# A change to a kernel

A Trainium2 kernel in Tile for eight cores. Each change is traced through the code before it is run; then its result is given, and at the end why.

## The inputs

From the reference program:

~~~python
D_MODEL = 1024
BATCH = 1
SEQ = 2048
DEPTH = 1
CTX_LEN = 256
GRID_W = 64
W_LRU = D_MODEL // 2
W_POOL = D_MODEL // 4
W_CONF = D_MODEL // 4
W_MIX = W_LRU + W_POOL + W_CONF
LRU_HEADS = 8
LRU_HD = W_LRU // LRU_HEADS
LRU_CONV = 4
LRU_C = 8.0
POOL_WINDOWS = (2, 4, 8, 16)
POOL_GROUPS = len(POOL_WINDOWS)
POOL_GD = W_POOL // POOL_GROUPS
CONF_K = 31
IN_WIDTHS = (W_LRU, W_LRU, W_POOL, W_POOL, W_CONF, W_CONF, W_CONF)
N_IN = sum(IN_WIDTHS)
IN_SPLITS = tuple(int(v) for v in np.cumsum(IN_WIDTHS)[:-1])
EPS = 1e-6
LN_EPS = 1e-5
kernel_name = "hybrid_lru_pool_conformer_dit"
~~~

The reference program's inputs, by name, type and shape, before any split over the cores:

~~~text
x: bfloat16 [1, 2048, 1024]
c: bfloat16 [1, 1024]
ctx: bfloat16 [1, 256, 1024]
c_ctx: bfloat16 [1024]
w_mod: bfloat16 [1, 1024, 3072]
b_mod: bfloat16 [1, 3072]
g_pre: bfloat16 [1, 1024]
w_in: bfloat16 [1, 1024, 2304]
lru_conv_w: bfloat16 [1, 4, 512]
lru_conv_b: bfloat16 [1, 512]
lru_wa: bfloat16 [1, 2, 8, 64, 64]
lru_ba: bfloat16 [1, 2, 512]
lru_wx: bfloat16 [1, 2, 8, 64, 64]
lru_bx: bfloat16 [1, 2, 512]
lru_lambda: bfloat16 [1, 2, 512]
pool_w: bfloat16 [1, 4, 64, 64]
pool_scale: bfloat16 [1, 256]
conf_dw: bfloat16 [1, 31, 256]
conf_dw_b: bfloat16 [1, 256]
conf_ln_g: bfloat16 [1, 256]
conf_ln_b: bfloat16 [1, 256]
conf_pw: bfloat16 [1, 256, 256]
w_out: bfloat16 [1, 1024, 1024]
g_post: bfloat16 [1, 1024]
~~~

## The kernel

This version passes the check below. Parts that the changes do not touch are left out, as marked.

~~~python
import numpy as np
import concourse.bass as bass
import concourse.tile as tile
from concourse import mybir
from concourse.libnrt import (
    PhysicalAddress,
    get_dma_mask_from_physical,
    logical_to_physical_core_id,
)
BF = mybir.dt.bfloat16
F32 = mybir.dt.float32
ACT = mybir.ActivationFunctionType
ALU = mybir.AluOpType
X = mybir.AxisListType.X
GROUPS = [list(range(8))]
def input_shard_spec():
    return {}
def _pos_table():
    def enc(p):
        omega = 1.0 / (10000.0 ** (np.arange(256, dtype=np.float32) / np.float32(256)))
        ang = p[:, None].astype(np.float32) * omega[None, :].astype(np.float32)
        return np.concatenate([np.sin(ang), np.cos(ang)], axis=-1)
    row = np.repeat(np.arange(32), 64)
    col = np.tile(np.arange(64), 32)
    return np.concatenate([enc(row), enc(col)], axis=-1).astype(np.float32)
def _pos_halo_table():
    pos = _pos_table()
    t = np.zeros((8, 32, 1024), np.float32)
    for pid in range(8):
        left = ((pid + 7) % 8) * 256 + 240
        right = ((pid + 1) % 8) * 256
        t[pid, 0:16] = pos[left : left + 16]
        t[pid, 16:32] = pos[right : right + 16]
    return t
NMASK = 128
NC_COLS = 2 + 3 * NMASK + 32
def _edge_table():
    t = np.ones((8, 128, 68), np.float32)
    t[0, :, 0:16] = 0.0
    t[7, :, 16:32] = 0.0
    t[0, :, 32:34] = 0.0
    t[7, :, 66:67] = 0.0
    for pid in range(8):
        t[pid, 0:67, 67] = t[pid, 0, 0:67]
    return t
def _core_table():
    t = np.zeros((8, 128, NC_COLS), np.float32)
    for pid in range(8):
        t[pid, :, 0] = 0.0 if pid == 0 else 1.0
        t[pid, :, 1] = 0.0 if pid == 7 else 1.0
        mA = np.ones((8, 2, 8), np.float32)
        nA = np.zeros((8, 2, 8), np.float32)
        mH = np.ones((8, 2, 8), np.float32)
        for u in range(8):
            if u < 4:
# ... lines 56 to 64 left out
        t[pid, :, 2 : 2 + 128] = mA.reshape(-1)
        t[pid, :, 130:258] = nA.reshape(-1)
        t[pid, :, 258:386] = mH.reshape(-1)
        for pt in range(2):
            for half in range(2):
                w = (2, 4, 8, 16)[2 * pt + half]
                ps = slice(64 * half, 64 * half + 64)
                for e in range(2):
                    for i in range(8):
# ... lines 74 to 76 left out
                        t[pid, ps, 386 + pt * 16 + e * 8 + i] = w / cnt
    return t
def kernel(tc, ins, outs):
# ... lines 80 to 91 left out
    con_np[:, 128:160] = np.tile(np.eye(32), (4, 1))
# ... lines 93 to 96 left out
    for pt in range(2):
# ... lines 98 to 100 left out
    x, ctx = ins["x"], ins["ctx"]
    ET = mybir.EngineType
    with ExitStack() as es:
        sb = es.enter_context(tc.sbuf_pool(name="sb", bufs=1))
        wk = es.enter_context(tc.sbuf_pool(name="wk", bufs=2))
        pa_ = es.enter_context(tc.psum_pool(name="pa", bufs=4))
        pg_ = es.enter_context(tc.psum_pool(name="pg", bufs=4))
        es.enter_context(tc.manual_schedule(engines={ET.PE, ET.Activation, ET.DVE, ET.Pool, ET.SP}))
        def bank(pool, name, dt=F32):
            n = 512 if dt == F32 else 1024
            return pool.tile([128, n], dt, tag="a" if pool is pa_ else "g", name=name)
        every = sb.tile([128, 8, 4], F32, name="every")
        mine = sb.tile([128, 4], F32, name="mine")
        rows_t = [sb.tile([128, 128], BF, name="rows%d" % i) for i in range(3)]
        for i in range(3):
            nc.vector.memset(rows_t[i][:], 0.0)
        xin = sb.tile([128, 3, 1024], BF, name="xin")
        pos = sb.tile([128, 2, 512], BF, name="pos")
        posc = sb.tile([128, 512], BF, name="posc")
        posh = sb.tile([128, 1024], BF, name="posh")
        xn = sb.tile([128, 3, 1024], BF, name="xn")
        epst = sb.tile([128, 1], F32, name="epst")
        nc.vector.memset(epst[:], 1e-6)
        dum = sb.tile([128, 1], F32, name="dum")
        off = {}
        def rows(key, eng, name, ap, n):
            c0 = off.get(key, 0)
            eng.dma_start(out=rows_t[key][c0 : c0 + n, :], in_=ap)
            off[name] = (key, c0)
            off[key] = c0 + n
        c_sb = sb.tile([128, 2, 8], BF, name="c_sb")
# ... lines 132 to 134 left out
        con = sb.tile([128, 416], BF, name="con")
        ident = con[:, 0:128]
        pid = nc.sync.partition_id()
        r0 = pid * 256
        wmod_r = ins["w_mod"][0].rearrange("(p k) n -> p k n", k=8)
        wmod = sb.tile([128, 8, 384], BF, tag="wmod", name="wmod")
# ... lines 141 to 145 left out
        cth = sb.tile([128, 2, 8], F32, name="cth")
        nc.scalar.activation(out=cth[:], in_=c_sb[:], func=ACT.Tanh, scale=0.5)
        pida = nc.scalar.partition_id()
        prva = nc.s_assert_within((pida + 7) % 8, 0, 7)
        nxta = nc.s_assert_within((pida + 1) % 8, 0, 7)
        nc.scalar.dma_start(out=xin[0:16, 2, :], in_=x[0, bass.ds(prva * 256 + 240, 16), :])
        nc.scalar.dma_start(out=xin[16:32, 2, :], in_=x[0, bass.ds(nxta * 256, 16), :])
        nc.sync.dma_start(out=posh[0:32, :], in_=posh_d[bass.ds(pid, 1), :, :].rearrange("o p n -> p (o n)"))
        nc.sync.dma_start(out=xin[:, 1, :], in_=x[0, bass.ds(r0 + 128, 128), :])
        nc.scalar.dma_start(out=xin[34:66, 2, :], in_=ctx[0, bass.ds(pida * 32, 32), :])
        prv = nc.s_assert_within((pid + 7) % 8, 0, 7)
        nxt = nc.s_assert_within((pid + 1) % 8, 0, 7)
        nc.sync.dma_start(out=xin[32:34, 2, :], in_=ctx[0, bass.ds(prv * 32 + 30, 2), :])
        nc.sync.dma_start(out=xin[66:67, 2, :], in_=ctx[0, bass.ds(nxt * 32, 1), :])
        edge = sb.tile([128, 68], F32, name="edge")
# ... lines 161 to 168 left out
        dwr = ins["conf_dw"][0]
        for s_ in range(4):
            n = 64 if s_ < 3 else 56
            nc.gpsimd.dma_start(out=rows_t[1][0:n, 32 * s_ : 32 * s_ + 32], in_=dwr[s_:31:4, :].rearrange("m (g c) -> m g c", c=32))
        cc = es.enter_context(ExitStack())
        col = tc.collective(replica_groups=GROUPS, shared_outs=[every[:]], sems=1)
        cc0 = cc.enter_context(col)
        w_in = sb.tile([128, 8, 2304], BF, tag="w_in", name="w_in")
        w_in_r = ins["w_in"][0].rearrange("(k p) n -> p k n", p=128)
        def load_w(c0, c1, k0=0, k1=8):
            nc.sync.dma_start(out=w_in[:, k0:k1, c0:c1], in_=w_in_r[:, k0:k1, c0:c1])
        load_w(0, 512, 0, 2)
        zeros = sb.tile([128, 256], BF, name="zeros")
        nc.vector.memset(zeros[:], 0.0)
        oneb = sb.tile([128, 128], BF, name="oneb")
        nc.vector.memset(oneb[:], 1.0)
        gw = sb.tile([128, 2, 2, 4, 128], BF, name="gw")
        nc.vector.memset(gw[:], 0.0)
        plw = sb.tile([128, 2, 128], BF, name="plw")
        nc.vector.memset(plw[:], 0.0)
        mexp = sb.tile([128, 3], F32, name="mexp")
        nc.vector.memset(mexp[:], -0.5)
        onef = sb.tile([128, 128], F32, name="onef")
        nc.vector.memset(onef[:], 1.0)
        mcol = sb.tile([128, 1], BF, name="mcol")
        nc.vector.memset(mcol[:], 1.0 / 256)
        csl = sb.tile([128, 2, 8], F32, name="csl")
        nc.vector.scalar_tensor_tensor(out=csl[:], in0=cth[:], scalar=1.0, in1=c_sb[:], op0=ALU.add, op1=ALU.mult)
        cs = sb.tile([128, 8, 2], BF, name="cs")
        nc.vector.tensor_scalar(out=cs[:].rearrange("p k v -> p v k"), in0=csl[:], scalar1=0.5, scalar2=None, op0=ALU.mult)
        pm = bank(pa_, "pm")
        vec = [sb.tile([128, 128], F32, name="vec%d" % i) for i in range(3)]
        vps = bank(pa_, "vps", BF)
        wps = bank(pa_, "wps")
        def warm(n):
            for _ in range(n):
                nc.tensor.matmul(wps[:, 0:256], lhsT=oneb[:], rhs=zeros[:], start=True, stop=True)
# ... lines 206 to 209 left out
        for i in range(2):
            nc.tensor.transpose(vps[:, i * 128 : i * 128 + 128], rows_t[i][:], ident)
        xp = xin
        ss = sb.tile([128, 4], F32, name="ss")
        sq = sb.tile([128, 1024], BF, name="sq")
        def addpos(t, h):
            sl = slice(512 * h, 512 * h + 512)
            nc.vector.tensor_tensor(out=xp[:, t, sl], in0=xin[:, t, sl], in1=posc[:] if h else pos[:, t, :], op=ALU.add)
        def V(name, n, i=0):
            key, c0 = off[name]
            return vec[key][:, c0 + i : c0 + i + n]
        ms = sb.tile([128, 3], F32, name="ms")
        rstd = sb.tile([128, 3], F32, name="rstd")
        def rms(t, n=128):
            nc.vector.tensor_scalar(out=ms[0:n, t : t + 1], in0=ss[0:n, t : t + 1], scalar1=1.0 / 1024, scalar2=1e-6, op0=ALU.mult, op1=ALU.add)
            nc.gpsimd.tensor_tensor(out=rstd[0:n, t : t + 1], in0=ms[0:n, t : t + 1], in1=mexp[0:n, t : t + 1], op=ALU.pow)
        def xnorm(t, n=128):
            nc.vector.tensor_scalar(out=xn[0:n, t, :], in0=xp[0:n, t, :], scalar1=rstd[0:n, t : t + 1], scalar2=None, op0=ALU.mult)
        def dsquare(t, sl, acc, n=128):
            nc.vector.scalar_tensor_tensor(out=sqd[0:n, sl], in0=xp[0:n, t, sl], scalar=1.0, in1=xp[0:n, t, sl], op0=ALU.mult, op1=ALU.mult, accum_out=acc)
        sqd = sb.tile([128, 1024], BF, name="sqd")
        addpos(0, 0)
        addpos(0, 1)
        dsquare(0, slice(0, 1024), ss[:, 0:1])
        rms(0)
# ... lines 235 to 237 left out
        nc.vector.tensor_tensor(out=xp[0:32, 2, :], in0=xin[0:32, 2, :], in1=posh[0:32, :], op=ALU.add)
        nc.scalar.activation(out=sq[0:67, :], in_=xp[0:67, 2, :], func=ACT.Square, accum_out=ss[0:67, 2:3])
# ... lines 240 to 243 left out
        xnorm(0)
        rms(2, 67)
        nc.vector.tensor_tensor(out=ss[:, 1:2], in0=ss[:, 1:2], in1=ss[:, 3:4], op=ALU.add)
        rms(1)
        nc.vector.tensor_copy(out=vec[0][:], in_=vps[:, 0:128])
        nc.vector.tensor_tensor(out=rstd[0:67, 2:3], in0=rstd[0:67, 2:3], in1=edge[0:67, 67:68], op=ALU.mult)
        xnorm(2, 67)
        xnorm(1)
        nc.vector.tensor_copy(out=vec[1][:], in_=vps[:, 128:256])
        lab = sb.tile([128, 8], F32, name="lab")
        nc.vector.tensor_scalar(out=lab[:], in0=V("lam", 8), scalar1=-1.0, scalar2=None, op0=ALU.mult)
        nab = sb.tile([128, 8], F32, name="nab")
        nc.vector.tensor_tensor(out=nab[:], in0=lab[:], in1=V("lam", 8), op=ALU.min)
        hb = sb.tile([128, 16], F32, name="hb")
        nc.vector.tensor_scalar(out=hb[:], in0=V("ba", 16), scalar1=0.5, scalar2=None, op0=ALU.mult)
        cc0.wait_inc(cc0.sems[0], 16, acquire=[every[:]])
        cc.close()
        mod = sb.tile([128, 2, 16], F32, name="mod")
        gs = sb.tile([128, 2, 8], F32, name="gs")
        ev = every[:].rearrange("p r (j v) -> p v (r j)", v=2)
        nc.vector.tensor_tensor(out=mod[:], in0=ev, in1=V("b_mod", 16).unsqueeze(1).broadcast_to([128, 2, 16]), op=ALU.add)
        nc.vector.scalar_tensor_tensor(out=gs[:], in0=mod[:, :, 8:16], scalar=1.0, in1=V("g_pre", 8).unsqueeze(1).broadcast_to([128, 2, 8]), op0=ALU.add, op1=ALU.mult)
# ... lines 266 to 277 left out
        core = sb.tile([128, NC_COLS], F32, name="core")
# ... lines 279 to 291 left out
        winv = sb.tile([128, 2], F32, name="winv")
        nc.sync.dma_start(out=winv[:], in_=winv_d[:, :])
        cpw = sb.tile([128, 2, 256], BF, name="cpw")
        nc.sync.dma_start(out=cpw[:], in_=ins["conf_pw"][0].rearrange("(k p) n -> p k n", p=128))
        w_out = sb.tile([128, 8, 1024], BF, name="w_out")
# ... lines 297 to 299 left out
        sp = sb.tile([128, 8], F32, name="sp")
        sp2 = sb.tile([128, 8], F32, name="sp2")
        hsh = sb.tile([128, 8, 67], F32, name="hsh")
# ... lines 303 to 306 left out
        diag = sb.tile([128, 16, 128], BF, name="diag")
# ... lines 308 to 310 left out
        w4d = sb.tile([128, 64, 32], BF, name="w4d")
        nc.gpsimd.tensor_tensor(
            out=w4d[:], in0=vec[1][:, 0:64].unsqueeze(2).broadcast_to([128, 64, 32]),
            in1=con[:, 128:160].unsqueeze(1).broadcast_to([128, 64, 32]), op=ALU.mult)
        NT = 323
        hx = sb.tile([128, 8, NT], BF, name="hx")
        tps = [bank(pg_, "tp", BF) for _ in range(2)]
        tph = bank(pg_, "tph", BF)
        def transposes(t):
            for k in range(8):
                o = (k % 4) * 256 + t * 128
                nc.tensor.transpose(tps[k // 4][:, o : o + 128], xn[:, t, k * 128 : k * 128 + 128], ident)
# ... lines 323 to 329 left out
        htmp = sb.tile([128, 8, 67], F32, name="htmp")
# ... lines 331 to 341 left out
        lex = sb.tile([128, 8], F32, name="lex")
        nc.scalar.activation(out=lex[:], in_=nab[:], func=ACT.Exp)
        lln = sb.tile([128, 8], F32, name="lln")
        nc.scalar.activation(out=lln[:], in_=lex[:], func=ACT.Ln, bias=1.0)
        nc.scalar.activation(out=dum[:], in_=epst[:], func=ACT.Tanh)
        def inproj(ct, lo, hi, name, pool=None):
            ps = bank(pool or pa_, name)
            for k in range(8):
                nc.tensor.matmul(ps[:, 0 : hi - lo], lhsT=w_in[:, k, ct * 128 : ct * 128 + 128], rhs=hx[:, k, lo:hi], start=(k == 0), stop=(k == 7))
            return ps
        hs = sb.tile([128, 8, 288], BF, name="hs")
        pk = sb.tile([128, 33], F32, name="pk")
        xc = [sb.tile([128, 288], BF, name="xc%d" % j) for j in range(4)]
        aa = [sb.tile([128, 2, 288], F32, name="aa%d" % j) for j in range(4)]
        t2 = [sb.tile([128, 2, 288], BF, name="t2%d" % j) for j in range(4)]
        vsl, cps_, tris = {}, {}, {}
        def vin(j):
            ps = inproj(j, 14, 323, "vin")
            vs = wk.tile([128, 310], BF, name="vs")
            nc.vector.tensor_copy(out=vs[:, 0:309], in_=ps[:, 0:309])
            vsl[j] = vs
        def conv(j):
            vs = vsl[j]
            cp = bank(pa_, "cp")
            for seg0, n, o in ((0, 256, 0), (274, 32, 256)):
                for tap in range(4):
                    nc.tensor.matmul(cp[:, o : o + n], lhsT=diag[:, tap * 4 + j, :], rhs=vs[:, seg0 + tap : seg0 + tap + n], start=(tap == 0), stop=(tap == 3))
            nc.vector.tensor_scalar(out=xc[j][:], in0=cp[:, 0:288], scalar1=V("conv_b", 1, j), scalar2=None, op0=ALU.add)
        def gates(j):
            y = wk.tile([128, 2, 288], F32, name="y")
            ti = wk.tile([128, 2, 288], BF, name="ti")
            for d in range(2):
# ... lines 374 to 378 left out
                tr = wk.tile([128, 288], F32, name="tr", bufs=4)
# ... lines 380 to 383 left out
        def expo(j):
            y, _ = tris[j]
            nc.scalar.activation(out=aa[j][:], in_=y[:], func=ACT.Exp, scale=-2.0)
            nc.scalar.activation(out=t2[j][:], in_=y[:], func=ACT.Tanh)
        def dseg(d, lo, hi):
            return slice(lo, hi) if d == 0 else slice(hi - 1, lo - 1 if lo > 0 else None, -1)
        ixs = [sb.tile([128, 2, 288], BF, name="ix%d" % j) for j in range(4)]
        cx = ixs
        def ixm(j):
            nc.vector.scalar_tensor_tensor(out=ixs[j][:], in0=tris[j][1][:], scalar=1.0, in1=xc[j][:].unsqueeze(1).broadcast_to([128, 2, 288]), op0=ALU.add, op1=ALU.mult)
        def cxm(j):
            nc.vector.scalar_tensor_tensor(out=cx[j][:], in0=aa[j][:], scalar=1.0, in1=ixs[j][:], op0=ALU.add, op1=ALU.mult)
        def aprod(j):
            nc.vector.tensor_reduce(out=pk[:, 8 + j : 3 + j : -4], in_=aa[j][:, :, 0:256], axis=X, op=ALU.mult)
            nc.vector.tensor_reduce(out=pk[:, j : 13 + j : 12], in_=aa[j][:, :, 256:288], axis=X, op=ALU.mult)
        zc = sb.tile([128, 2, 288], BF, name="zc")
        cgp, cvp, cth2 = {}, {}, {}
        def conf_g(t):
            cgp[t] = inproj(14 + t, 0, 288, "cg")
        def conf_tanh(t):
            cth2[t] = sb.tile([128, 288], BF, name="cth2_%d" % t)
            nc.scalar.activation(out=cth2[t][:], in_=cgp[t][:, 0:288], func=ACT.Tanh, scale=0.5)
        def conf_v(t):
            cvp[t] = inproj(12 + t, 0, 288, "cv")
        def conf_z(t):
            nc.vector.scalar_tensor_tensor(out=zc[:, t, :], in0=cth2[t][:], scalar=1.0, in1=cvp[t][:, 0:288], op0=ALU.add, op1=ALU.mult)
        vp = sb.tile([128, 2, 288], F32, name="vp")
        def pool_in(t):
            ps = inproj(8 + t, 0, 288, "pv")
            nc.vector.tensor_copy(out=vp[:, t, :], in_=ps[:, 0:288])
        accs = {}
        def window(t):
            acc = sb.tile([128, 288], F32, name="pacc%d" % t)
            s2 = sb.tile([128, 288], F32, tag="s2", name="s2")
            nc.gpsimd.tensor_tensor(out=s2[:, 1:288], in0=vp[:, t, 0:287], in1=vp[:, t, 1:288], op=ALU.add)
            s4 = sb.tile([128, 288], F32, tag="s4", name="s4")
# ... lines 420 to 422 left out
            else:
                s8 = sb.tile([128, 288], F32, name="s8")
                nc.gpsimd.tensor_tensor(out=s8[:, 4:285], in0=s4[:, 2:283], in1=s4[:, 6:287], op=ALU.add)
                s16 = sb.tile([128, 288], F32, name="s16")
# ... lines 427 to 431 left out
            for e, c0 in ((0, 16), (1, 264)):
                nc.gpsimd.tensor_tensor(out=acc[:, c0 : c0 + 8], in0=acc[:, c0 : c0 + 8], in1=core[:, 386 + t * 16 + e * 8 : 386 + t * 16 + e * 8 + 8], op=ALU.mult)
            accs[t] = acc
        Gm = sb.tile([128, 8], F32, name="Gm")
        G = sb.tile([128, 8], F32, name="G")
        gds = sb.tile([128, 8, 128], BF, name="gds")
        Gb = sb.tile([128, 1024], BF, name="Gb")
        def gate_rows():
            nc.vector.tensor_tensor(out=Gm[:], in0=rx[:, :, 32], in1=V("b_mod", 8, 16), op=ALU.add)
            nc.vector.tensor_tensor(out=G[:], in0=Gm[:], in1=V("g_post", 8), op=ALU.mult)
            nc.gpsimd.tensor_tensor(out=gds[:], in0=ident.unsqueeze(1).broadcast_to([128, 8, 128]), in1=G[:].unsqueeze(2).broadcast_to([128, 8, 128]), op=ALU.mult)
        def gate_rows2():
            for h in range(2):
                gbp = bank(pg_, "gbps")
                for q in range(4):
                    nc.tensor.matmul(gbp[:, q * 128 : q * 128 + 128], lhsT=oneb[:], rhs=gds[:, h * 4 + q, :], start=True, stop=True)
                nc.scalar.copy(out=Gb[:, h * 512 : h * 512 + 512], in_=gbp[:])
# ... lines 449 to 494 left out
        def gate_in(m, ct):
            gps[m] = inproj(ct, 16, 272, "gps")
        def silu_gate(m):
            nc.scalar.activation(out=S[:, m, :], in_=gps[m][:, 0:256], func=ACT.Silu)
        def local(j):
            b = cx[j]
            nc.vector.tensor_tensor(out=b[:], in0=cx[j][:], in1=sr[j][:], op=ALU.mult)
            for d in range(2):
                for lo, hi in ((0, 256), (256, 288)):
                    sl = dseg(d, lo, hi)
                    nc.vector.tensor_tensor_scan(out=hs[:, 2 * j + d, sl], data0=aa[j][:, d, sl], data1=b[:, d, sl], initial=0.0, op0=ALU.mult, op1=ALU.add)
        pmg = bank(pg_, "pmg")
        for k in range(8):
            nc.tensor.matmul(pmg[:, 0:1], lhsT=wmod[:, k, 256:384], rhs=cs[:, k, 0:1], start=(k == 0), stop=(k == 7))
        vps2 = bank(pg_, "vps2", BF)
        nc.tensor.transpose(vps2[:, 0:128], rows_t[2][:], ident)
        nc.vector.tensor_copy(out=vec[2][:], in_=vps2[:, 0:128])
        nc.vector.tensor_copy(out=pk[:, 32:33], in_=pmg[:, 0:1])
        S = sb.tile([128, 8, 256], BF, tag="S", name="S")
        gate_in(4, 10)
        gate_in(5, 11)
        gate_in(0, 4)
        gate_in(1, 5)
        z4 = sb.tile([128, 8, 284], BF, name="z4")
        for g in range(8):
# ... lines 520 to 524 left out
        local(0)
        local(1)
        local(2)
        local(3)
        for d, sl in ((0, slice(287, 254, -32)), (1, slice(0, 257, 256))):
            nc.vector.tensor_copy(out=pk[:, 16:32].rearrange("p (k d j) -> p d j k", k=2, d=2)[:, d], in_=hs[:, d:8:2, sl])
        rx = sb.tile([128, 8, 33], F32, name="rx")
        with tc.collective(replica_groups=GROUPS, shared_outs=[rx[:]], sems=1) as cc:
            cc.remote_dma_broadcast_einops(rx[:], pk[:], remote_sem=cc.sems[0], repeat="R p f -> S p R f")
            cc.wait_inc(cc.sems[0], 16, acquire=[rx[:]])
        silu_gate(4)
        silu_gate(5)
        silu_gate(0)
        silu_gate(1)
# ... lines 539 to 546 left out
        yc = sb.tile([128, 2, 256], BF, name="yc")
# ... lines 548 to 558 left out
        csq = sb.tile([128, 2, 256], BF, name="csq")
        cen = sb.tile([128, 2, 256], BF, name="cen")
# ... lines 561 to 565 left out
        dds, pls = [], []
        for t in range(2):
            dd = sb.tile([128, 256], BF, name="dd%d" % t)
            nc.vector.scalar_tensor_tensor(out=dd[:], in0=accs[t][:, 16:272], scalar=winv[:, t : t + 1], in1=vp[:, t, 16:272], op0=ALU.mult, op1=ALU.subtract)
            dds.append(dd)
        gate_in(6, 16)
# ... lines 572 to 575 left out
        for t in range(2):
            ps = bank(pg_, "plps")
            nc.tensor.matmul(ps[:, 0:256], lhsT=plw[:, t, :], rhs=dds[t][:], start=True, stop=True)
            pls.append(ps)
# ... lines 580 to 582 left out
        var = sb.tile([128, 2], F32, name="var")
        nc.vector.tensor_scalar(out=var[:], in0=vps_[:, 0:2], scalar1=1e-5, scalar2=None, op0=ALU.add)
        rs = sb.tile([128, 2], F32, name="rs")
        nc.gpsimd.tensor_tensor(out=rs[:], in0=var[:], in1=mexp[:, 0:2], op=ALU.pow)
        z = sb.tile([128, 8, 256], BF, name="z")
        for t in range(2):
            nc.vector.scalar_tensor_tensor(out=z[:, 4 + t, :], in0=pls[t][:, 0:256], scalar=V("pool_scale", 1, t), in1=S[:, 4 + t, :], op0=ALU.mult, op1=ALU.mult)
        rd = wk.tile([128, 2, 128], F32, name="rd")
# ... lines 591 to 595 left out
        ops = {}
        def oproj(t, h, m, first=False, last=False):
            if first:
                ops[t, h] = bank(pa_, "ops")
            nc.tensor.matmul(ops[t, h][:], lhsT=z[:, m, t * 128 : t * 128 + 128], rhs=w_out[:, m, h * 512 : h * 512 + 512], start=first, stop=last)
        for t in range(2):
            for h in range(2):
                oproj(t, h, 4, first=True)
                oproj(t, h, 5)
        rxv = rx[:, :, 0:32].rearrange("p r (a k u) -> p a u k r", a=2, k=2)
        cA = sb.tile([128, 8, 2, 8], F32, name="cA")
        cH = sb.tile([128, 8, 2, 8], F32, name="cH")
        msk = lambda i: core[:, 2 + 128 * i : 130 + 128 * i].rearrange("p (u k r) -> p u k r", u=8, k=2)
        nc.vector.tensor_tensor(out=cA[:], in0=rxv[:, 0], in1=msk(0), op=ALU.mult)
        nc.vector.tensor_tensor(out=cH[:], in0=rxv[:, 1], in1=msk(2), op=ALU.mult)
        nc.vector.tensor_tensor(out=cA[:], in0=cA[:], in1=msk(1), op=ALU.add)
        hin = sb.tile([128, 128], F32, name="hin")
        cAf = cA[:].rearrange("p u k r -> p (u k r)")
        cHf = cH[:].rearrange("p u k r -> p (u k r)")
        gate_rows()
        nc.vector.tensor_tensor_scan(out=hin[:, 0:64], data0=cAf[:, 0:64], data1=cHf[:, 0:64], initial=0.0, op0=ALU.mult, op1=ALU.add)
        nc.vector.tensor_tensor_scan(out=hin[:, 127:63:-1], data0=cAf[:, 127:63:-1], data1=cHf[:, 127:63:-1], initial=0.0, op0=ALU.mult, op1=ALU.add)
        nrm = sb.tile([128, 2, 256], BF, name="nrm")
        yl = sb.tile([128, 2, 256], BF, name="yl")
# ... lines 620 to 622 left out
        pws = []
# ... lines 624 to 628 left out
        gate_rows2()
        nc.scalar.activation(out=dum[:], in_=epst[:], func=ACT.Sqrt)
        h2 = sb.tile([128, 4, 2, 256], BF, name="h2")
        hsum = sb.tile([128, 4, 256], BF, name="hsum")
        def rescan(j, d):
            sl = dseg(d, 0, 256)
            c0 = j * 16 + 15 if d == 0 else 64 + j * 16
            nc.vector.tensor_tensor_scan(out=h2[:, j, d, sl], data0=aa[j][:, d, sl], data1=cx[j][:, d, sl], initial=hin[:, c0 : c0 + 1], op0=ALU.mult, op1=ALU.add)
        def hadd(j):
            nc.vector.tensor_tensor(out=hsum[:, j, :], in0=h2[:, j, 0, :], in1=h2[:, j, 1, :], op=ALU.add)
        def hmul(j):
            nc.vector.tensor_tensor(out=z[:, j, :], in0=hsum[:, j, :], in1=S[:, j, :], op=ALU.mult)
        rescan(0, 0)
        rescan(0, 1)
        rescan(1, 0)
        hadd(0)
        rescan(1, 1)
        hmul(0)
        for t in range(2):
            nc.vector.tensor_tensor(out=z[:, 6 + t, :], in0=pws[t][:, 0:256], in1=S[:, 6 + t, :], op=ALU.mult)
        hadd(1)
        rescan(2, 0)
        hmul(1)
        rescan(2, 1)
        rescan(3, 0)
        hadd(2)
        rescan(3, 1)
        hmul(2)
        hadd(3)
        hmul(3)
        for m in (0, 6, 7, 1, 2):
            for t in range(2):
                for h in range(2):
                    oproj(t, h, m)
        fin = [sb.tile([128, 1024], BF, name="fin%d" % t) for t in range(2)]
        oss = sb.tile([128, 2, 2], F32, name="oss")
        for t in range(2):
            for h in range(2):
                oproj(t, h, 3, last=True)
# ... lines 668 to 670 left out
            om = wk.tile([128, 1], F32, name="om")
            oG = wk.tile([128, 512], BF, name="oG")
            nc.vector.tensor_tensor(out=oG[:], in0=ops[t, 0][:], in1=Gb[:, lo], op=ALU.mult)
            nc.vector.tensor_tensor(out=om[:], in0=oss[:, t, 0:1], in1=oss[:, t, 1:2], op=ALU.add)
            ost = wk.tile([128, 1], F32, name="ost")
            nc.scalar.activation(out=ost[:], in_=om[:], func=ACT.Sqrt, scale=1.0 / 1024, bias=epst[:])
            orr = wk.tile([128, 1], F32, name="orr")
            nc.vector.reciprocal(out=orr[:], in_=ost[:])
            oS = wk.tile([128, 512], BF, name="oS")
            nc.scalar.activation(out=oS[:], in_=ops[t, 1][:], func=ACT.Copy, scale=orr[:])
            nc.vector.scalar_tensor_tensor(out=fin[t][:, lo], in0=oG[:], scalar=orr[:], in1=xp[:, t, lo], op0=ALU.mult, op1=ALU.add)
            oM = wk.tile([128, 512], BF, name="oM")
            nc.vector.tensor_tensor(out=oM[:], in0=oS[:], in1=Gb[:, hi], op=ALU.mult)
            nc.vector.tensor_tensor(out=fin[t][:, hi], in0=oM[:], in1=xp[:, t, hi], op=ALU.add)
        gat = sb.tile([128, 16, 1024], BF, tag="w_in", name="gat")
        with tc.collective(replica_groups=GROUPS, shared_outs=[gat[:]], sems=14) as cc:
# ... lines 687 to 703 left out
~~~

## The check

Each version is built for the chip and then run in the instruction-level simulator with its race detector on. The run must end, and the outputs must be finite and agree with the reference within bounds. A version can fail by a data race, a semaphore race, a deadlock, NaN or inf, wrong values, a read of memory that it has not written, or a refusal by the build. The simulator fills memory that was never written with NaN and refuses most reads of bytes that still belong to an earlier tile. Tile gives a tile its slot at its first write; tiles of one tag take their slots in the order in which the code first writes them, while other ready work may be reordered; a deadlock over slots is found when the kernel is built. The race detector takes semaphore waits and drains, with what follows from them, as order. Queue order serves between TensorE's matmuls and transposes, except in the row-tile case below; on another engine it does not order a compute instruction's write after an earlier compute instruction's read, whatever the distance. It also counts as data races, when nothing orders them, two engines on one PSUM bank and 32-partition quadrant, reads included; two matmuls from different row tiles of one tiling mode into one bank and quadrant; and two Pool instructions in which different Q7 cores both read or both write the same 16 partitions, the cores being counted from each operand's start partition. A wait on an engine's compute instruction covers its earlier compute instructions. Most reads of SBUF or PSUM bytes last written under another tensor's name are refused, padding included.

## Change 1, to the kernel above

~~~diff
--- before.py
+++ after.py
@@ -32,7 +32,7 @@
         t[pid, 0:16] = pos[left : left + 16]
         t[pid, 16:32] = pos[right : right + 16]
     return t
-NMASK = 128
+NMASK = 64
 NC_COLS = 2 + 3 * NMASK + 32
 def _edge_table():
     t = np.ones((8, 128, 68), np.float32)
@@ -48,11 +48,11 @@
     for pid in range(8):
         t[pid, :, 0] = 0.0 if pid == 0 else 1.0
         t[pid, :, 1] = 0.0 if pid == 7 else 1.0
-        mA = np.ones((8, 2, 8), np.float32)
-        nA = np.zeros((8, 2, 8), np.float32)
-        mH = np.ones((8, 2, 8), np.float32)
-        for u in range(8):
-            if u < 4:
+        mA = np.ones((4, 2, 8), np.float32)
+        nA = np.zeros((4, 2, 8), np.float32)
+        mH = np.ones((4, 2, 8), np.float32)
+        for u in range(4):
+            if u < 2:
                 mA[u, 0, 0] = 0.0
                 for r in range(8):
                     if r >= pid:
@@ -62,9 +62,9 @@
                 for r in range(8):
                     if r <= pid:
                         mA[u, 0, r], nA[u, 0, r], mH[u, 0, r] = 0.0, 1.0, 0.0
-        t[pid, :, 2 : 2 + 128] = mA.reshape(-1)
-        t[pid, :, 130:258] = nA.reshape(-1)
-        t[pid, :, 258:386] = mH.reshape(-1)
+        t[pid, :, 2:66] = mA.reshape(-1)
+        t[pid, :, 66:130] = nA.reshape(-1)
+        t[pid, :, 130:194] = mH.reshape(-1)
         for pt in range(2):
             for half in range(2):
                 w = (2, 4, 8, 16)[2 * pt + half]
@@ -74,7 +74,7 @@
                         tl = i if e == 0 else 248 + i
                         tg = pid * 256 + tl
                         cnt = min(tg + w // 2, 2048) - max(tg - w // 2, 0)
-                        t[pid, ps, 386 + pt * 16 + e * 8 + i] = w / cnt
+                        t[pid, ps, 194 + pt * 16 + e * 8 + i] = w / cnt
     return t
 def kernel(tc, ins, outs):
     nc = tc.nc
@@ -145,18 +145,20 @@
         nc.sync.dma_start(out=wmod[:, :, 0:256], in_=wmod_r[:, :, bass.ds(r0, 256)])
         cth = sb.tile([128, 2, 8], F32, name="cth")
         nc.scalar.activation(out=cth[:], in_=c_sb[:], func=ACT.Tanh, scale=0.5)
-        pida = nc.scalar.partition_id()
-        prva = nc.s_assert_within((pida + 7) % 8, 0, 7)
-        nxta = nc.s_assert_within((pida + 1) % 8, 0, 7)
-        nc.scalar.dma_start(out=xin[0:16, 2, :], in_=x[0, bass.ds(prva * 256 + 240, 16), :])
-        nc.scalar.dma_start(out=xin[16:32, 2, :], in_=x[0, bass.ds(nxta * 256, 16), :])
         nc.sync.dma_start(out=posh[0:32, :], in_=posh_d[bass.ds(pid, 1), :, :].rearrange("o p n -> p (o n)"))
         nc.sync.dma_start(out=xin[:, 1, :], in_=x[0, bass.ds(r0 + 128, 128), :])
-        nc.scalar.dma_start(out=xin[34:66, 2, :], in_=ctx[0, bass.ds(pida * 32, 32), :])
-        prv = nc.s_assert_within((pid + 7) % 8, 0, 7)
-        nxt = nc.s_assert_within((pid + 1) % 8, 0, 7)
-        nc.sync.dma_start(out=xin[32:34, 2, :], in_=ctx[0, bass.ds(prv * 32 + 30, 2), :])
-        nc.sync.dma_start(out=xin[66:67, 2, :], in_=ctx[0, bass.ds(nxt * 32, 1), :])
+        dwr = ins["conf_dw"][0]
+        for s_ in range(4):
+            n = 64 if s_ < 3 else 56
+            nc.scalar.dma_start(out=rows_t[1][0:n, 32 * s_ : 32 * s_ + 32], in_=dwr[s_:31:4, :].rearrange("m (g c) -> m g c", c=32))
+        pidp = nc.gpsimd.partition_id()
+        prv = nc.s_assert_within((pidp + 7) % 8, 0, 7)
+        nxt = nc.s_assert_within((pidp + 1) % 8, 0, 7)
+        nc.gpsimd.dma_start(out=xin[0:16, 2, :], in_=x[0, bass.ds(prv * 256 + 240, 16), :])
+        nc.gpsimd.dma_start(out=xin[16:32, 2, :], in_=x[0, bass.ds(nxt * 256, 16), :])
+        nc.gpsimd.dma_start(out=xin[34:66, 2, :], in_=ctx[0, bass.ds(pidp * 32, 32), :])
+        nc.gpsimd.dma_start(out=xin[32:34, 2, :], in_=ctx[0, bass.ds(prv * 32 + 30, 2), :])
+        nc.gpsimd.dma_start(out=xin[66:67, 2, :], in_=ctx[0, bass.ds(nxt * 32, 1), :])
         edge = sb.tile([128, 68], F32, name="edge")
         nc.sync.dma_start(out=edge[:], in_=edge_d[bass.ds(pid, 1), :, :].rearrange("o p n -> p (o n)"))
         rows(0, nc.gpsimd, "b_mod", ins["b_mod"][0].rearrange("(r p) -> r p", p=128), 24)
@@ -166,10 +168,6 @@
         rows(0, nc.gpsimd, "conv_b", ins["lru_conv_b"][0].rearrange("(r p) -> r p", p=128), 4)
         rows(0, nc.gpsimd, "ba", ins["lru_ba"][0].rearrange("d (r p) -> (d r) p", p=128), 8)
         rows(0, nc.gpsimd, "bx", ins["lru_bx"][0].rearrange("d (r p) -> (d r) p", p=128), 8)
-        dwr = ins["conf_dw"][0]
-        for s_ in range(4):
-            n = 64 if s_ < 3 else 56
-            nc.gpsimd.dma_start(out=rows_t[1][0:n, 32 * s_ : 32 * s_ + 32], in_=dwr[s_:31:4, :].rearrange("m (g c) -> m g c", c=32))
         cc = es.enter_context(ExitStack())
         col = tc.collective(replica_groups=GROUPS, shared_outs=[every[:]], sems=1)
         cc0 = cc.enter_context(col)
@@ -208,6 +206,8 @@
             for k in range(8):
                 nc.tensor.matmul(pm[:, 2 * j : 2 * j + 2], lhsT=wmod[:, k, j * 128 : (j + 1) * 128], rhs=cs[:, k, :], start=(k == 0), stop=(k == 7))
         for i in range(2):
+            if i == 1:
+                warm(8)
             nc.tensor.transpose(vps[:, i * 128 : i * 128 + 128], rows_t[i][:], ident)
         xp = xin
         ss = sb.tile([128, 4], F32, name="ss")
@@ -230,38 +230,31 @@
         sqd = sb.tile([128, 1024], BF, name="sqd")
         addpos(0, 0)
         addpos(0, 1)
-        dsquare(0, slice(0, 1024), ss[:, 0:1])
-        rms(0)
+        nc.scalar.activation(out=sq[:], in_=xp[:, 0, :], func=ACT.Square, accum_out=ss[:, 0:1])
+        nc.vector.tensor_tensor(out=xp[0:32, 2, :], in0=xin[0:32, 2, :], in1=posh[0:32, :], op=ALU.add)
+        nc.scalar.activation(out=sq[0:67, :], in_=xp[0:67, 2, :], func=ACT.Square, accum_out=ss[0:67, 2:3])
         nc.vector.tensor_copy(out=mine[:], in_=pm[:, 0:4])
         cc0.remote_dma_broadcast_einops(every[:], mine[:], remote_sem=cc0.sems[0], repeat="R p f -> S p R f")
         nc.gpsimd.memset(w_in[:, 2, 0:2], 0.0)
-        nc.vector.tensor_tensor(out=xp[0:32, 2, :], in0=xin[0:32, 2, :], in1=posh[0:32, :], op=ALU.add)
-        nc.scalar.activation(out=sq[0:67, :], in_=xp[0:67, 2, :], func=ACT.Square, accum_out=ss[0:67, 2:3])
+        nc.vector.tensor_copy(out=vec[0][:], in_=vps[:, 0:128])
+        rms(0)
         addpos(1, 0)
         addpos(1, 1)
         nc.scalar.activation(out=sq[:, 0:512], in_=xp[:, 1, 0:512], func=ACT.Square, accum_out=ss[:, 1:2])
         dsquare(1, slice(512, 1024), ss[:, 3:4])
-        xnorm(0)
         rms(2, 67)
         nc.vector.tensor_tensor(out=ss[:, 1:2], in0=ss[:, 1:2], in1=ss[:, 3:4], op=ALU.add)
+        xnorm(0)
         rms(1)
-        nc.vector.tensor_copy(out=vec[0][:], in_=vps[:, 0:128])
         nc.vector.tensor_tensor(out=rstd[0:67, 2:3], in0=rstd[0:67, 2:3], in1=edge[0:67, 67:68], op=ALU.mult)
         xnorm(2, 67)
-        xnorm(1)
-        nc.vector.tensor_copy(out=vec[1][:], in_=vps[:, 128:256])
-        lab = sb.tile([128, 8], F32, name="lab")
-        nc.vector.tensor_scalar(out=lab[:], in0=V("lam", 8), scalar1=-1.0, scalar2=None, op0=ALU.mult)
-        nab = sb.tile([128, 8], F32, name="nab")
-        nc.vector.tensor_tensor(out=nab[:], in0=lab[:], in1=V("lam", 8), op=ALU.min)
-        hb = sb.tile([128, 16], F32, name="hb")
-        nc.vector.tensor_scalar(out=hb[:], in0=V("ba", 16), scalar1=0.5, scalar2=None, op0=ALU.mult)
         cc0.wait_inc(cc0.sems[0], 16, acquire=[every[:]])
         cc.close()
         mod = sb.tile([128, 2, 16], F32, name="mod")
         gs = sb.tile([128, 2, 8], F32, name="gs")
         ev = every[:].rearrange("p r (j v) -> p v (r j)", v=2)
         nc.vector.tensor_tensor(out=mod[:], in0=ev, in1=V("b_mod", 16).unsqueeze(1).broadcast_to([128, 2, 16]), op=ALU.add)
+        xnorm(1)
         nc.vector.scalar_tensor_tensor(out=gs[:], in0=mod[:, :, 8:16], scalar=1.0, in1=V("g_pre", 8).unsqueeze(1).broadcast_to([128, 2, 8]), op0=ALU.add, op1=ALU.mult)
         load_w(0, 512, 2, 8)
         for wi, nm in ((0, "lru_wa"), (1, "lru_wx")):
@@ -327,6 +320,12 @@
         warm(2)
         transposes(1)
         warm(18)
+        lab = sb.tile([128, 8], F32, name="lab")
+        nab = sb.tile([128, 8], F32, name="nab")
+        hb = sb.tile([128, 16], F32, name="hb")
+        nc.vector.tensor_scalar(out=lab[:], in0=V("lam", 8), scalar1=-1.0, scalar2=None, op0=ALU.mult)
+        nc.vector.tensor_scalar(out=hb[:], in0=V("ba", 16), scalar1=0.5, scalar2=None, op0=ALU.mult)
+        nc.vector.tensor_tensor(out=nab[:], in0=lab[:], in1=V("lam", 8), op=ALU.min)
         htmp = sb.tile([128, 8, 67], F32, name="htmp")
         tphv = tph[:, 0:544].rearrange("p (k c) -> p k c", c=68)
         for lo, hi, v in ((0, 32, 0), (32, 67, 1)):
@@ -344,13 +343,14 @@
         lln = sb.tile([128, 8], F32, name="lln")
         nc.scalar.activation(out=lln[:], in_=lex[:], func=ACT.Ln, bias=1.0)
         nc.scalar.activation(out=dum[:], in_=epst[:], func=ACT.Tanh)
+        nc.vector.tensor_copy(out=vec[1][:], in_=vps[:, 128:256])
         def inproj(ct, lo, hi, name, pool=None):
             ps = bank(pool or pa_, name)
             for k in range(8):
                 nc.tensor.matmul(ps[:, 0 : hi - lo], lhsT=w_in[:, k, ct * 128 : ct * 128 + 128], rhs=hx[:, k, lo:hi], start=(k == 0), stop=(k == 7))
             return ps
         hs = sb.tile([128, 8, 288], BF, name="hs")
-        pk = sb.tile([128, 33], F32, name="pk")
+        pk = [sb.tile([128, 16 + q], F32, name="pk%d" % q) for q in range(2)]
         xc = [sb.tile([128, 288], BF, name="xc%d" % j) for j in range(4)]
         aa = [sb.tile([128, 2, 288], F32, name="aa%d" % j) for j in range(4)]
         t2 = [sb.tile([128, 2, 288], BF, name="t2%d" % j) for j in range(4)]
@@ -394,8 +394,9 @@
         def cxm(j):
             nc.vector.scalar_tensor_tensor(out=cx[j][:], in0=aa[j][:], scalar=1.0, in1=ixs[j][:], op0=ALU.add, op1=ALU.mult)
         def aprod(j):
-            nc.vector.tensor_reduce(out=pk[:, 8 + j : 3 + j : -4], in_=aa[j][:, :, 0:256], axis=X, op=ALU.mult)
-            nc.vector.tensor_reduce(out=pk[:, j : 13 + j : 12], in_=aa[j][:, :, 256:288], axis=X, op=ALU.mult)
+            p, jj = pk[j // 2], j % 2
+            nc.vector.tensor_reduce(out=p[:, 4 + jj : 1 + jj : -2], in_=aa[j][:, :, 0:256], axis=X, op=ALU.mult)
+            nc.vector.tensor_reduce(out=p[:, jj : 7 + jj : 6], in_=aa[j][:, :, 256:288], axis=X, op=ALU.mult)
         zc = sb.tile([128, 2, 288], BF, name="zc")
         cgp, cvp, cth2 = {}, {}, {}
         def conf_g(t):
@@ -430,14 +431,14 @@
                 hp = slice(64 * half, 64 * half + 64)
                 nc.gpsimd.tensor_copy(out=acc[hp, 16:272], in_=s_[hp, 16:272])
             for e, c0 in ((0, 16), (1, 264)):
-                nc.gpsimd.tensor_tensor(out=acc[:, c0 : c0 + 8], in0=acc[:, c0 : c0 + 8], in1=core[:, 386 + t * 16 + e * 8 : 386 + t * 16 + e * 8 + 8], op=ALU.mult)
+                nc.gpsimd.tensor_tensor(out=acc[:, c0 : c0 + 8], in0=acc[:, c0 : c0 + 8], in1=core[:, 194 + t * 16 + e * 8 : 194 + t * 16 + e * 8 + 8], op=ALU.mult)
             accs[t] = acc
         Gm = sb.tile([128, 8], F32, name="Gm")
         G = sb.tile([128, 8], F32, name="G")
         gds = sb.tile([128, 8, 128], BF, name="gds")
         Gb = sb.tile([128, 1024], BF, name="Gb")
         def gate_rows():
-            nc.vector.tensor_tensor(out=Gm[:], in0=rx[:, :, 32], in1=V("b_mod", 8, 16), op=ALU.add)
+            nc.vector.tensor_tensor(out=Gm[:], in0=rx[1][:, :, 16], in1=V("b_mod", 8, 16), op=ALU.add)
             nc.vector.tensor_tensor(out=G[:], in0=Gm[:], in1=V("g_post", 8), op=ALU.mult)
             nc.gpsimd.tensor_tensor(out=gds[:], in0=ident.unsqueeze(1).broadcast_to([128, 8, 128]), in1=G[:].unsqueeze(2).broadcast_to([128, 8, 128]), op=ALU.mult)
         def gate_rows2():
@@ -503,38 +504,32 @@
                 for lo, hi in ((0, 256), (256, 288)):
                     sl = dseg(d, lo, hi)
                     nc.vector.tensor_tensor_scan(out=hs[:, 2 * j + d, sl], data0=aa[j][:, d, sl], data1=b[:, d, sl], initial=0.0, op0=ALU.mult, op1=ALU.add)
+        S = sb.tile([128, 8, 256], BF, tag="S", name="S")
+        gate_in(4, 10)
+        gate_in(5, 11)
         pmg = bank(pg_, "pmg")
         for k in range(8):
             nc.tensor.matmul(pmg[:, 0:1], lhsT=wmod[:, k, 256:384], rhs=cs[:, k, 0:1], start=(k == 0), stop=(k == 7))
         vps2 = bank(pg_, "vps2", BF)
         nc.tensor.transpose(vps2[:, 0:128], rows_t[2][:], ident)
-        nc.vector.tensor_copy(out=vec[2][:], in_=vps2[:, 0:128])
-        nc.vector.tensor_copy(out=pk[:, 32:33], in_=pmg[:, 0:1])
-        S = sb.tile([128, 8, 256], BF, tag="S", name="S")
-        gate_in(4, 10)
-        gate_in(5, 11)
-        gate_in(0, 4)
-        gate_in(1, 5)
         z4 = sb.tile([128, 8, 284], BF, name="z4")
-        for g in range(8):
+        def replicate(g):
             t, q = g // 4, g % 4
             ps = bank(pg_, "z4ps")
             for s_ in range(4):
                 nc.tensor.matmul(ps[32 * s_ : 32 * s_ + 32, 0:284], lhsT=ident[:, 32 * q : 32 * q + 32], rhs=zc[:, t, 1 + s_ : 285 + s_], start=True, stop=True)
             nc.scalar.copy(out=z4[:, g, :], in_=ps[:, 0:284])
-        local(0)
-        local(1)
-        local(2)
-        local(3)
-        for d, sl in ((0, slice(287, 254, -32)), (1, slice(0, 257, 256))):
-            nc.vector.tensor_copy(out=pk[:, 16:32].rearrange("p (k d j) -> p d j k", k=2, d=2)[:, d], in_=hs[:, d:8:2, sl])
-        rx = sb.tile([128, 8, 33], F32, name="rx")
-        with tc.collective(replica_groups=GROUPS, shared_outs=[rx[:]], sems=1) as cc:
-            cc.remote_dma_broadcast_einops(rx[:], pk[:], remote_sem=cc.sems[0], repeat="R p f -> S p R f")
-            cc.wait_inc(cc.sems[0], 16, acquire=[rx[:]])
         silu_gate(4)
         silu_gate(5)
+        replicate(0)
+        replicate(1)
+        gate_in(0, 4)
+        replicate(2)
+        replicate(3)
+        gate_in(1, 5)
         silu_gate(0)
+        for g in range(4, 8):
+            replicate(g)
         silu_gate(1)
         ccp = []
         for t in range(2):
@@ -544,6 +539,23 @@
                     g = t * 4 + q
                     nc.tensor.matmul(ps[32 * q : 32 * q + 32, 0:256], lhsT=w4d[:, m * 8 + g, :], rhs=z4[:, g, 4 * m : 4 * m + 256], start=(m == 0), stop=(m == 7))
             ccp.append(ps)
+        local(0)
+        local(1)
+        def pack(q):
+            for d, sl in ((0, slice(287, 254, -32)), (1, slice(0, 257, 256))):
+                nc.vector.tensor_copy(out=pk[q][:, 8:16].rearrange("p (k d j) -> p d j k", k=2, d=2)[:, d], in_=hs[:, 4 * q + d : 4 * q + 4 : 2, sl])
+        rx = [sb.tile([128, 8, 16 + q], F32, name="rx%d" % q) for q in range(2)]
+        with tc.collective(replica_groups=GROUPS, shared_outs=[rx[0][:], rx[1][:]], sems=2) as cc:
+            pack(0)
+            cc.remote_dma_broadcast_einops(rx[0][:], pk[0][:], remote_sem=cc.sems[0], repeat="R p f -> S p R f")
+            nc.vector.tensor_copy(out=vec[2][:], in_=vps2[:, 0:128])
+            nc.vector.tensor_copy(out=pk[1][:, 16:17], in_=pmg[:, 0:1])
+            local(2)
+            local(3)
+            pack(1)
+            cc.remote_dma_broadcast_einops(rx[1][:], pk[1][:], remote_sem=cc.sems[1], repeat="R p f -> S p R f")
+            cc.wait_inc(cc.sems[0], 16, acquire=[rx[0][:]])
+            cc.wait_inc(cc.sems[1], 16, acquire=[rx[1][:]])
         yc = sb.tile([128, 2, 256], BF, name="yc")
         for t in range(2):
             nc.scalar.activation(out=yc[:, t, :], in_=ccp[t][:, 0:256], func=ACT.Identity, scale=0.5, bias=V("dw_b", 1, t))
@@ -568,103 +580,101 @@
             dd = sb.tile([128, 256], BF, name="dd%d" % t)
             nc.vector.scalar_tensor_tensor(out=dd[:], in0=accs[t][:, 16:272], scalar=winv[:, t : t + 1], in1=vp[:, t, 16:272], op0=ALU.mult, op1=ALU.subtract)
             dds.append(dd)
+        for t in range(2):
+            ps = bank(pg_, "plps")
+            nc.tensor.matmul(ps[:, 0:256], lhsT=plw[:, t, :], rhs=dds[t][:], start=True, stop=True)
+            pls.append(ps)
         gate_in(6, 16)
         vps_ = bank(pg_, "varps")
         for tb in range(2):
             for k in range(2):
                 nc.tensor.matmul(vps_[:, tb : tb + 1], lhsT=csq[:, k, tb * 128 : tb * 128 + 128], rhs=mcol[:], start=(k == 0), stop=(k == 1))
-        for t in range(2):
-            ps = bank(pg_, "plps")
-            nc.tensor.matmul(ps[:, 0:256], lhsT=plw[:, t, :], rhs=dds[t][:], start=True, stop=True)
-            pls.append(ps)
         gate_in(7, 17)
         silu_gate(6)
         silu_gate(7)
+        z = sb.tile([128, 8, 256], BF, name="z")
+        for t in range(2):
+            nc.vector.scalar_tensor_tensor(out=z[:, 4 + t, :], in0=pls[t][:, 0:256], scalar=V("pool_scale", 1, t), in1=S[:, 4 + t, :], op0=ALU.mult, op1=ALU.mult)
+        msk = lambda i: core[:, 2 + 64 * i : 66 + 64 * i].rearrange("p (u k r) -> p u k r", u=4, k=2)
+        hin = [sb.tile([128, 64], F32, name="hin%d" % q) for q in range(2)]
+        def carry(q):
+            rxv = rx[q][:, :, 0:16].rearrange("p r (a k u) -> p a u k r", a=2, k=2)
+            cA = sb.tile([128, 4, 2, 8], F32, name="cA%d" % q)
+            cH = sb.tile([128, 4, 2, 8], F32, name="cH%d" % q)
+            nc.vector.tensor_tensor(out=cA[:], in0=rxv[:, 0], in1=msk(0), op=ALU.mult)
+            nc.vector.tensor_tensor(out=cH[:], in0=rxv[:, 1], in1=msk(2), op=ALU.mult)
+            nc.vector.tensor_tensor(out=cA[:], in0=cA[:], in1=msk(1), op=ALU.add)
+            a = cA[:].rearrange("p u k r -> p (u k r)")
+            h = cH[:].rearrange("p u k r -> p (u k r)")
+            nc.vector.tensor_tensor_scan(out=hin[q][:, 0:32], data0=a[:, 0:32], data1=h[:, 0:32], initial=0.0, op0=ALU.mult, op1=ALU.add)
+            nc.vector.tensor_tensor_scan(out=hin[q][:, 63:31:-1], data0=a[:, 63:31:-1], data1=h[:, 63:31:-1], initial=0.0, op0=ALU.mult, op1=ALU.add)
+        h2 = sb.tile([128, 4, 2, 256], BF, name="h2")
+        hsum = sb.tile([128, 4, 256], BF, name="hsum")
+        def rescan(j, d):
+            sl = dseg(d, 0, 256)
+            c0 = (j % 2) * 16 + 15 if d == 0 else 32 + (j % 2) * 16
+            nc.vector.tensor_tensor_scan(out=h2[:, j, d, sl], data0=aa[j][:, d, sl], data1=cx[j][:, d, sl], initial=hin[j // 2][:, c0 : c0 + 1], op0=ALU.mult, op1=ALU.add)
+        def hout(j, eng):
+            eng.tensor_tensor(out=hsum[:, j, :], in0=h2[:, j, 0, :], in1=h2[:, j, 1, :], op=ALU.add)
+            eng.tensor_tensor(out=z[:, j, :], in0=hsum[:, j, :], in1=S[:, j, :], op=ALU.mult)
+        ops = {}
+        def oproj(m, first=False, last=False, ts=(0, 1)):
+            for t in ts:
+                for h in range(2):
+                    if first:
+                        ops[t, h] = bank(pa_, "ops")
+                    nc.tensor.matmul(ops[t, h][:], lhsT=z[:, m, t * 128 : t * 128 + 128], rhs=w_out[:, m, h * 512 : h * 512 + 512], start=first, stop=last)
+        carry(0)
+        rescan(0, 0)
+        rescan(0, 1)
+        hout(0, nc.gpsimd)
         var = sb.tile([128, 2], F32, name="var")
         nc.vector.tensor_scalar(out=var[:], in0=vps_[:, 0:2], scalar1=1e-5, scalar2=None, op0=ALU.add)
         rs = sb.tile([128, 2], F32, name="rs")
         nc.gpsimd.tensor_tensor(out=rs[:], in0=var[:], in1=mexp[:, 0:2], op=ALU.pow)
-        z = sb.tile([128, 8, 256], BF, name="z")
-        for t in range(2):
-            nc.vector.scalar_tensor_tensor(out=z[:, 4 + t, :], in0=pls[t][:, 0:256], scalar=V("pool_scale", 1, t), in1=S[:, 4 + t, :], op0=ALU.mult, op1=ALU.mult)
+        oproj(4, first=True)
+        rescan(1, 0)
+        rescan(1, 1)
+        hout(1, nc.gpsimd)
         rd = wk.tile([128, 2, 128], F32, name="rd")
         for tb in range(2):
             nc.vector.tensor_scalar(out=rd[:, tb, :], in0=ident, scalar1=rs[:, tb : tb + 1], scalar2=None, op0=ALU.mult)
         rps = bank(pg_, "rps")
         for tb in range(2):
             nc.tensor.matmul(rps[:, tb * 128 : tb * 128 + 128], lhsT=onef[:], rhs=rd[:, tb, :], start=True, stop=True)
-        ops = {}
-        def oproj(t, h, m, first=False, last=False):
-            if first:
-                ops[t, h] = bank(pa_, "ops")
-            nc.tensor.matmul(ops[t, h][:], lhsT=z[:, m, t * 128 : t * 128 + 128], rhs=w_out[:, m, h * 512 : h * 512 + 512], start=first, stop=last)
-        for t in range(2):
-            for h in range(2):
-                oproj(t, h, 4, first=True)
-                oproj(t, h, 5)
-        rxv = rx[:, :, 0:32].rearrange("p r (a k u) -> p a u k r", a=2, k=2)
-        cA = sb.tile([128, 8, 2, 8], F32, name="cA")
-        cH = sb.tile([128, 8, 2, 8], F32, name="cH")
-        msk = lambda i: core[:, 2 + 128 * i : 130 + 128 * i].rearrange("p (u k r) -> p u k r", u=8, k=2)
-        nc.vector.tensor_tensor(out=cA[:], in0=rxv[:, 0], in1=msk(0), op=ALU.mult)
-        nc.vector.tensor_tensor(out=cH[:], in0=rxv[:, 1], in1=msk(2), op=ALU.mult)
-        nc.vector.tensor_tensor(out=cA[:], in0=cA[:], in1=msk(1), op=ALU.add)
-        hin = sb.tile([128, 128], F32, name="hin")
-        cAf = cA[:].rearrange("p u k r -> p (u k r)")
-        cHf = cH[:].rearrange("p u k r -> p (u k r)")
+        oproj(5)
+        carry(1)
         gate_rows()
-        nc.vector.tensor_tensor_scan(out=hin[:, 0:64], data0=cAf[:, 0:64], data1=cHf[:, 0:64], initial=0.0, op0=ALU.mult, op1=ALU.add)
-        nc.vector.tensor_tensor_scan(out=hin[:, 127:63:-1], data0=cAf[:, 127:63:-1], data1=cHf[:, 127:63:-1], initial=0.0, op0=ALU.mult, op1=ALU.add)
         nrm = sb.tile([128, 2, 256], BF, name="nrm")
         yl = sb.tile([128, 2, 256], BF, name="yl")
         for t in range(2):
             nc.vector.tensor_tensor(out=nrm[:, t, :], in0=rps[:, 0:256], in1=cen[:, t, :], op=ALU.mult)
             nc.scalar.activation(out=yl[:, t, :], in_=nrm[:, t, :], func=ACT.Silu, scale=V("ln_g", 1, t), bias=V("ln_b", 1, t))
+        oproj(0)
         pws = []
         for t in range(2):
             ps = bank(pg_, "pwps")
             for k in range(2):
                 nc.tensor.matmul(ps[:, 0:256], lhsT=cpw[:, k, t * 128 : t * 128 + 128], rhs=yl[:, k, :], start=(k == 0), stop=(k == 1))
             pws.append(ps)
+        rescan(2, 0)
+        rescan(2, 1)
+        hout(2, nc.vector)
+        oproj(1)
+        for t in range(2):
+            nc.vector.tensor_tensor(out=z[:, 6 + t, :], in0=pws[t][:, 0:256], in1=S[:, 6 + t, :], op=ALU.mult)
         gate_rows2()
         nc.scalar.activation(out=dum[:], in_=epst[:], func=ACT.Sqrt)
-        h2 = sb.tile([128, 4, 2, 256], BF, name="h2")
-        hsum = sb.tile([128, 4, 256], BF, name="hsum")
-        def rescan(j, d):
-            sl = dseg(d, 0, 256)
-            c0 = j * 16 + 15 if d == 0 else 64 + j * 16
-            nc.vector.tensor_tensor_scan(out=h2[:, j, d, sl], data0=aa[j][:, d, sl], data1=cx[j][:, d, sl], initial=hin[:, c0 : c0 + 1], op0=ALU.mult, op1=ALU.add)
-        def hadd(j):
-            nc.vector.tensor_tensor(out=hsum[:, j, :], in0=h2[:, j, 0, :], in1=h2[:, j, 1, :], op=ALU.add)
-        def hmul(j):
-            nc.vector.tensor_tensor(out=z[:, j, :], in0=hsum[:, j, :], in1=S[:, j, :], op=ALU.mult)
-        rescan(0, 0)
-        rescan(0, 1)
-        rescan(1, 0)
-        hadd(0)
-        rescan(1, 1)
-        hmul(0)
-        for t in range(2):
-            nc.vector.tensor_tensor(out=z[:, 6 + t, :], in0=pws[t][:, 0:256], in1=S[:, 6 + t, :], op=ALU.mult)
-        hadd(1)
-        rescan(2, 0)
-        hmul(1)
-        rescan(2, 1)
+        oproj(6)
         rescan(3, 0)
-        hadd(2)
         rescan(3, 1)
-        hmul(2)
-        hadd(3)
-        hmul(3)
-        for m in (0, 6, 7, 1, 2):
-            for t in range(2):
-                for h in range(2):
-                    oproj(t, h, m)
+        hout(3, nc.vector)
+        oproj(7)
+        oproj(2)
         fin = [sb.tile([128, 1024], BF, name="fin%d" % t) for t in range(2)]
         oss = sb.tile([128, 2, 2], F32, name="oss")
         for t in range(2):
-            for h in range(2):
-                oproj(t, h, 3, last=True)
+            oproj(3, last=True, ts=(t,))
             lo, hi = slice(0, 512), slice(512, 1024)
             nc.scalar.activation(out=sq[:, lo], in_=ops[t, 0][:], func=ACT.Square, accum_out=oss[:, t, 0:1])
             nc.scalar.activation(out=sq[:, hi], in_=ops[t, 1][:], func=ACT.Square, accum_out=oss[:, t, 1:2])
~~~

### Trace

1. The diff in order.
   - Constants: NMASK 128 to 64; masks go from 8 to 4 chain indices; table offsets become 2, 66, 130, 194.
   - Halo and ctx loads of `xin[.., 2, :]` move from the scalar and sync queues to gpsimd; the `dwr` loads into `rows_t[1]` move from gpsimd to scalar.
   - `warm(8)` goes before the second transpose into `vps`.
   - `dsquare(0, ...)` becomes a ScalarE Square; `vec[0]` is copied earlier; `xnorm` calls are reordered.
   - `vec[1]`'s copy, with `lab`, `nab` and `hb`, leaves the block before `wait_inc`. `lab`/`nab`/`hb` go after `warm(18)`; the `vec[1]` copy goes after the dummy Tanh.
   - `pk`, `rx`, `hin`, `cA` and `cH` split into two; `aprod`, `carry`, `rescan` and `gate_rows` are re-indexed.
   - `pmg`, `vps2`, `replicate`, the gates, `local` and one collective with two semaphores are reordered.
   - The tail: `plps` before `varps`, `z` earlier, `hout` partly on gpsimd, `oproj` by m.

2. Table sizes. NC_COLS = 2 + 192 + 32 = 226. The masks hold 4*2*8 = 64 values each, at 2:66, 66:130, 130:194. The pool weights start at 194 and end at 194 + 16 + 8 + 8 = 226. `window` reads 194 + t*16 + e*8, and `msk(i)` starts at 2, 66, 130. These agree. The body of `_core_table` is partly left out; the fills shown use `u < 2`, in line with two channels per direction.

3. Halo loads. `rows_t[1]` is memset by VectorE near the top and then loaded from the scalar queue; Tile tracks that write-after-write whichever queue issues it. The rows 0:16, 16:32, 32:34, 34:66 and 66:67 of `xin[:, 2]` still cover 0:67. `prva`, `nxta` and `pida` lose their printed users together with their definitions. A hidden use of them could sit in lines 161 to 168, but the diff prints most of that area's context and none appears.

4. First norm. ScalarE Square writes `ss[:, 0:1]` over all 1024 columns of `xp[:, 0]`; `rms(0)` reads it afterwards. Both steps have one writer and a later reader, and `sq` is reused by the same engine under tracked dependencies. `vec[0]` is copied from `vps[:, 0:128]` after the transpose of `rows_t[0]`, before `V("b_mod", 16)` in `mod`. For `V("lam", 8)`, the new `lab` line comes after the `vec[0]` copy. Whether `lam` has key 0 or 1 is in a left-out or partly shown line; no fault is charged to it.

5. Who reads `vec[1]`, now that its copy moved? The only printed write of it in the new version is `nc.vector.tensor_copy(out=vec[1][:], in_=vps[:, 128:256])`, after `nc.scalar.activation(out=dum[:], in_=epst[:], func=ACT.Tanh)`. The printed reader is:
   `nc.gpsimd.tensor_tensor(out=w4d[:], in0=vec[1][:, 0:64].unsqueeze(2)..., in1=con[:, 128:160]..., op=ALU.mult)`.
   It stands right after the `diag` lines and before `NT = 323`. In the old text that is about line 312. The old `vec[1]` copy stood near line 251, ahead of it.

6. Does the diff also move the `w4d` line? The hunk at old 230 ends near old line 267, and the next begins at old 327. Old 312 lies between them, so `w4d` stays. The new copy falls in the hunk at old 344, after `transposes`, `htmp`, `lex` and `lln`. The read therefore comes first in program order, by some thirty lines. It is at the body's indentation, not within a `def`, so it is not deferred as `conv` and `gates` are.

7. Could the scheduler carry the copy ahead of the read? Dependencies are derived from the order in which the code touches the tile. Read first and write second gives a write-after-read edge, which makes the VectorE copy wait for the Pool multiply, the wrong way round. `manual_schedule` also lists DVE and Pool. Nothing makes Pool wait for the copy.

8. Could other code have filled those bytes? `vec` is allocated as `sb.tile([128, 128], F32, name="vec%d" % i)` in a pool with bufs=1, and unlike `rows_t`, `gw` or `zeros` it gets no memset. Only three copies write the three `vec` tiles. At the Pool multiply, columns 0:64 of `vec1` have had no write; the tile does not even have a slot from a first write. All 64*32 products per partition take `in0` from there. The read is certain on every schedule and every core. `w4d` goes into the conformer depthwise matmul as `lhsT=w4d[:, m * 8 + g, :]`, so NaN would spread to `ccp` if the read were let through.

9. The split payload. Chain layout is a*8 + k*4 + d*2 + jj. `p[:, 4 + jj : 1 + jj : -2]` gives 4, 2 for jj=0 and 5, 3 for jj=1, that is d=0 in k=1 and d=1 in k=0, as the old 8+j, 4+j meant. `p[:, jj : 7 + jj : 6]` gives 0, 6 and 1, 7. `pack(q)` writes columns 8:16 from `hs[:, 4q+d : 4q+4 : 2]`: rows 0, 2 then 1, 3 for q=0, and 4, 6 then 5, 7 for q=1. Column 16 exists only in `pk[1]` (width 17) and is read as `rx[1][:, :, 16]`. `rescan` takes column 15 or 31 for d=0 and 32 or 48 for d=1: the ends of each 16-wide chain in its scan direction.

10. Collective semaphores. Two broadcasts use `cc.sems[0]` and `cc.sems[1]`, each waited to 16 with its own `rx` acquired. Separate counters leave no ambiguity between the increments.

11. PSUM slots. `pmg` and `vps2` now stay in `pg` while `z4ps` passes through eight times. Four slots leave two for `z4ps`, drained by ScalarE. Were a `z4ps` to need `pmg`'s slot, it would wait for the VectorE copy behind `local(0)`, `local(1)` and `pack(0)`, whose printed operands `aa`, `cx` and `hs` do not come from `z4`. No cycle appears in the printed lines.

12. Pool work in `hout(0)` and `hout(1)`: `h2`, `hsum`, `S` and `z` are all SBUF, legal for GpSimd, and all start at partition 0, so each core rereads only its own 16 partitions, which spares the add-to-multiply pair the stale-read hazard the Trainium skill's GPSIMD page gives for partitions a different core wrote.

13. Weighing. The payload, mask and semaphore changes hold on the printed lines. The moved `vec[1]` copy leaves `w4d` reading bytes with no writer, certain and early. The forecast is a read of never-written memory; NaN downstream is the same fault seen later, and a refusal at build is a smaller possibility because the tile has no slot yet.

Verdict before the run: it reads memory that it has not written, or goes out of bounds (chance of passing: 4 in 100).

### Result

The version read memory that it had not written, or went out of bounds.

~~~text
concourse.bass_interp.WorkerFailure: Worker process crashed during simulation: 1 (exit code 1), 2 (exit code 1), 3 (exit code 1), 4 (exit code 1), 5 (exit code 1), 6 (exit code 1), 7 (exit code 1), 8 (exit code 1)
Worker 1 raised RuntimeError: Attempt to read data for sbuf tensor vec1_186 (id: 34) accessed memory that's uninitialized
(The other workers' errors are in this exception's `raised`, and on stderr.)
~~~

## Trying a fix

Steps 5 to 8 found this fault: the message's `vec1_186` is `vec[1]`, read on all eight workers before its copy. The copy must precede `w4d` and any left-out reader; directly after `gs` still keeps it behind `wait_inc` and the critical `mod`/`gs` pair.

~~~diff
--- before.py
+++ after.py
@@ -257,4 +257,5 @@
         xnorm(1)
         nc.vector.scalar_tensor_tensor(out=gs[:], in0=mod[:, :, 8:16], scalar=1.0, in1=V("g_pre", 8).unsqueeze(1).broadcast_to([128, 2, 8]), op0=ALU.add, op1=ALU.mult)
+        nc.vector.tensor_copy(out=vec[1][:], in_=vps[:, 128:256])
         load_w(0, 512, 2, 8)
         for wi, nm in ((0, "lru_wa"), (1, "lru_wx")):
@@ -344,5 +345,4 @@
         nc.scalar.activation(out=lln[:], in_=lex[:], func=ACT.Ln, bias=1.0)
         nc.scalar.activation(out=dum[:], in_=epst[:], func=ACT.Tanh)
-        nc.vector.tensor_copy(out=vec[1][:], in_=vps[:, 128:256])
         def inproj(ct, lo, hi, name, pool=None):
             ps = bank(pool or pa_, name)
~~~

The copy follows the second transpose into `vps` and comes before `w4d`, so the Pool multiply now waits for written bytes. No tile or slot is added, and `vps` is released sooner. What remains is a fault hidden by the early stop: a left-out read ahead of its write, or a semaphore trouble in the split collective. The printed lines show neither, so a pass is more likely than not. Chance of passing: 79 in 100.

The patched version passed the check.

The run confirms the cure: `w4d` now reads bytes that the copy has written (not run on a chip). It gives up the late place of that copy, though the copy still follows `gs`; moving the `w4d` lines below the late copy was another place. "read on all eight workers" is more than the message shows: its text is worker 1's, and the others show only exit code 1. Left-out lines may still read `vec[1]`, `lab`, `nab` or `hb`; the pass shows that none of them reads bytes before they are written.

## Why change 1 failed

The check's own rule decides: a Pool multiply's read of memory that the kernel has not written is refused. Before the change the copy of `vec[1]` stood ahead of the first `wait_inc`, and so ahead of `w4d`. A chip would be harmed (not run), as the code settles: `w4d` would be built from whatever SBUF held, and it is `lhsT` of the depthwise matmuls that fill `ccp`.

The trace in hindsight. The forecast before the run was right. Steps 5 to 8 decided it. Step 11 is false in its list "printed operands `aa`, `cx` and `hs`": `local` also reads `sr[j]`, whose producer is in left-out lines, so the no-cycle finding rested partly on unseen code; the patched version keeps that sequence and passes. Step 4 left the key of `lam` open, and the patched version leaves it open too, since both `vec` copies now come before `lab`. Step 3's doubt about hidden users of `prva` or `pida` rested on left-out lines and is settled by the pass. Step 6's "some thirty lines" is short: by the line marks of the kernel and the hunk headers of change 1, the multiply ends at line 307 of the failing version and the copy stands at line 346, 39 lines later; the order, which is what counts, is as step 6 says.

To carry over. When a change moves the instruction that first fills a tile or part of one, list every reader of those bytes, including direct ones such as `vec[1][:, 0:64]` in unchanged lines between hunks, and check that each still comes after that write in program order.
